# A change to a kernel

A Trainium2 kernel in Tile for eight cores. Each change is traced through the code before it is run; then its result is given, and at the end why.

## The inputs

From the reference program:

~~~python
D_MODEL = 1024
BATCH = 1
SEQ = 512
DEPTH = 1
HEAD_SIZE = 64
D_RWKV = D_MODEL
N_HEADS_RWKV = D_RWKV // HEAD_SIZE
DECAY_RANK = 64
AAA_RANK = 64
GATE_RANK = 128
VRES_RANK = 32
D_CONV = D_MODEL
CONV_WIDTH = 31
D_FF = 4 * D_MODEL
RMS_EPS = 1e-6
LN_EPS = 1e-5
GN_EPS = 64e-5
N_SHIFT = 3 * D_RWKV + DECAY_RANK + AAA_RANK + GATE_RANK
N_COLS = N_SHIFT + 2 * D_CONV + D_RWKV + D_CONV
RWKV_SPLITS = [D_RWKV, 2 * D_RWKV, 3 * D_RWKV, 3 * D_RWKV + DECAY_RANK, 3 * D_RWKV + DECAY_RANK + AAA_RANK]
kernel_name = "rwkv7_conformer_gated_hybrid"
_first_inputs = setup_float32
_narrow_inputs = setup_float32
~~~

## The kernel

This version passes the check below. Parts that the changes do not touch are left out, as marked.

~~~python
import numpy as np
from concourse import mybir
import concourse.bass as bass
import concourse.tile as tile
DT = mybir.dt
BF = DT.bfloat16
F32 = DT.float32
AF = mybir.ActivationFunctionType
OP = mybir.AluOpType
GROUPS = [list(range(8))]
SH8 = ("core_a", "core_b", "hbm")
LEVELS = (2, 4, 8, 16, 32)
CDEC = 0.6065306597126334
SHARE = {'ada2': 'xt', 'wfo': 'dg', 'hg0': 'ada1', 'hg1': 'wlo', 'zn': 'junk', 'zth': 'junk2', 'glt': 'thw', 'thr': 'L', 'thb': 'dgx', 'x1b': 'wk', 'prt00': 'wr', 'prt01': 'wv', 'prt10': 'wcb', 'prt11': 'wca', 'rcv00': 'wgc', 'rcv01': 'wgr', 'rcv10': 'zr', 'rcv11': 'MT', 'ya0': 'xt', 'ya1': 'ada1', 'xg0': 't1_3_0', 'xg1': 't1_1_0', 'x10': 't1_2_0', 'x11': 't1_0_0', 'm1t0': 't1_3_1', 'm1t1': 't1_1_1', 'fr0_0': 'Gab0', 'fr1_0': 'Gab1', 'fr2_0': 'Gak0', 'fr3_0': 'Gak1', 'fr0_1': 'R0', 'fr1_1': 'R1', 'fr2_1': 'Tm0', 'fr3_1': 'Tm1'}
def input_shard_spec():
    s = {}
    for k in ("w0", "a0", "k_k", "k_a", "gn_gain", "gn_bias", "conv_b"):
        s[k] = (None, SH8)
    s["r_k"] = (None, SH8, None)
    s["conv_w"] = (None, None, SH8)
    for k in ("w_decay_up", "w_aaa_up", "w_gate_up", "w_ff_in"):
        s[k] = (None, None, SH8)
    s["w_ff_out"] = (None, SH8, None)
    return s
def _const_table():
    p = np.arange(128)[:, None]
    m = np.arange(128)[None, :]
    cols = {}
    parts = []
    off = 0
    def add(name, a):
        nonlocal off
        a = np.asarray(a, np.float32)
        cols[name] = (off, a.shape[1])
        parts.append(a)
        off += a.shape[1]
    add("id", p == m)
    add("bones", (p // 64) == (m // 64))
    same = (p // 64) == (m // 64)
    add("mus", same & (p < m))
    add("mui", same & (p <= m))
    add("z1", (p == m) | ((p % 2 == 0) & (m == p + 1)))
    q = np.arange(64)[None, :]
    for b in (1,) + LEVELS:
        s = 2 * b * (q // b) + q % b
        add(f"pm{b}", (((p // (2 * b)) == (s // (2 * b))) & ((p // b) % 2 == 1)) | (p == s))
    add("hsel", np.concatenate([(p < 64), (p >= 64)], 1))
    add("sel", (p % 32) == (m % 32))
    return np.concatenate(parts, 1), cols
def kernel(tc, ins, outs):
    nc = tc.nc
    V, S, T, G, Q = nc.vector, nc.scalar, nc.tensor, nc.gpsimd, nc.sync
# ... lines 53 to 55 left out
    NCT = tab.shape[1]
    def tt(o, a, b, op, e=None):
        (e or V).tensor_tensor(out=o, in0=a, in1=b, op=op)
    def ts(o, a, s1, s2, o0, o1=None, e=None):
        if o1 is None:
            (e or V).tensor_scalar(out=o, in0=a, scalar1=s1, scalar2=None, op0=o0)
        else:
            (e or V).tensor_scalar(out=o, in0=a, scalar1=s1, scalar2=s2, op0=o0, op1=o1)
    def stt(o, a, s, b, o0, o1, **kw):
        V.scalar_tensor_tensor(out=o, in0=a, scalar=s, in1=b, op0=o0, op1=o1, **kw)
    act = S.activation
    pid = nc.partition_id()
    with tc.sbuf_pool(name="sb", bufs=1) as sb, \
         tc.tile_pool(name="psA", bufs=2, space=bass.MemoryType.PSUM) as psA, \
         tc.tile_pool(name="psC", bufs=1, space=bass.MemoryType.PSUM) as psC, \
         tc.tile_pool(name="psB", bufs=5, space=bass.MemoryType.PSUM) as psB:
        def st(name, shape, dt=BF):
            return sb.tile(shape, dt, name=name, tag=SHARE.get(name, name))
        def pa():
            return psA.tile([128, 512], F32, name="pa")
        def pc():
            return psC.tile([128, 512], F32, name="pc")
        def pb(dt=F32):
            return psB.tile([128, 512 if dt == F32 else 1024], dt, name="pb")
        def bcast(out, in_, **kw):
            with tc.collective(replica_groups=GROUPS, shared_outs=[out], sems=1) as cc:
                (rs,) = cc.sems
                inc = cc.remote_dma_broadcast_einops(out, in_, remote_sem=rs, **kw)
                cc.wait_inc(rs, inc, acquire=[out])
        ct = st("ct", [128, NCT])
        ada1 = st("ada1", [128, 8, 256])
        adav = ins["ada_w"][0].rearrange("(p k) n -> p k n", k=8)
        Q.dma_start(out=ada1[:], in_=adav[:, :, bass.ds(pid * 256, 256)])
        ccr = st("ccr", [128, 8])
        S.dma_start(out=ccr[:], in_=ins["c"][0].rearrange("(p k) -> p k", k=8))
        S.dma_start(out=ct[:, 0:128], in_=ctab[:, 0:128])
        rv = lambda ap: ap.rearrange("(k p) -> k p", p=128)
        rm = st("rm", [128, 128])
        V.memset(rm[:], 0.0)
        S.dma_start(out=rm[0:8, :], in_=rv(ins["norm_mix_gain"][0]))
        S.dma_start(out=rm[8:56, :], in_=rv(ins["ada_b"][0]))
        rows = st("rows", [128, 128])
        V.memset(rows[:], 0.0)
        xt = st("xt", [128, 4, 1024])
        for i in range(4):
            Q.dma_start(out=xt[:, i, :], in_=ins["x"][0, i * 128:(i + 1) * 128, :])
        Q.dma_start(out=ct[:, 128:NCT], in_=ctab[:, 128:NCT])
        for i, k in enumerate(("k_k", "w0", "a0", "k_a", "gn_gain", "gn_bias", "conv_b")):
            if i < 4:
                G.dma_start(out=rows[i:i + 1, :], in_=ins[k][:, :])
        G.dma_start(out=rows[8:11, :], in_=ins["mu_shift"][0, 0:3072].rearrange("(j n) -> j n", j=3)[:, bass.ds(pid * 128, 128)])
        G.dma_start(out=rows[11:13, :], in_=rv(ins["mu_shift"][0, 3072:3328]))
        for i, k in enumerate(("k_k", "w0", "a0", "k_a", "gn_gain", "gn_bias", "conv_b")):
            if i >= 4:
                Q.dma_start(out=rows[i:i + 1, :], in_=ins[k][:, :])
        Q.dma_start(out=rows[7:8, :], in_=ins["r_k"].rearrange("a b c -> a (b c)"))
        Q.dma_start(out=rows[13:44, :], in_=ins["conv_w"][0])
        Q.dma_start(out=rows[44:52, :], in_=rv(ins["conv_ln_gain"][0]))
        Q.dma_start(out=rows[52:60, :], in_=rv(ins["conv_ln_bias"][0]))
        Q.dma_start(out=rows[60:68, :], in_=rv(ins["norm_ffn_gain"][0]))
        def C(n):
            o, w = cols[n]
            return ct[:, o:o + w]
        ident = C("id")
        ep = st("ep", [128, 4], F32)
        for j, e in enumerate((1e-6, 64e-5, 1e-5)):
            V.memset(ep[:, j:j + 1], e)
        def lnrs(out, in_, eps_col, scale, tmp):
            act(tmp, in_, AF.Ln, scale=scale, bias=ep[0:tmp.shape[0], eps_col:eps_col + 1])
            act(out, tmp, AF.Exp, scale=-0.5)
        cth = st("cth", [128, 8])
        act(cth[:], ccr[:], AF.Tanh, scale=0.5)
        cact = st("cact", [128, 8])
        stt(cact[:], cth[:], 1.0, ccr[:], OP.add, OP.mult)
        dum = st("dum", [128, 1], F32)
        act(dum[:], ep[:, 0:1], AF.Ln)
        def modmm(w, n, name):
            ps = pb()
            for i in range(n):
                for k in range(8):
                    T.matmul(ps[:, i:i + 1], w[:, k, i * 128:(i + 1) * 128], cact[:, k:k + 1], start=(k == 0), stop=(k == 7))
            o = st(name, [128, n], F32)
            ts(o[:], ps[:, 0:n], 0.5, None, OP.mult)
            return o
        m1 = modmm(ada1, 2, "m1")
        mod = st("mod", [128, 8, 2], F32)
        bcast(mod[:], m1[:], repeat="R p f -> S p R f")
        win = ins["w_in"][0].rearrange("(k p) n -> p k n", p=128)
        def gate(t, src):
            V.tensor_copy(t, src)
        def wload(name, base, width, dyn=True, g=None):
            w = st(name, [128, 8, width])
            if g is not None:
                gate(w[:, 0, 0:1], g)
            src = win[:, :, bass.ds(pid * 128 + base, width)] if dyn else win[:, :, base:base + width]
            Q.dma_start(out=w[:], in_=src)
            return w
        wlo = wload("wlo", 3072, 256, False, g=m1[:, 0:1])
        wk = wload("wk", 1024, 128)
        wr = wload("wr", 0, 128)
        wdec = st("wdec", [128, 128])
        Q.dma_start(out=wdec[0:64, :], in_=ins["w_decay_up"][0])
        Q.dma_start(out=wdec[64:128, :], in_=ins["w_aaa_up"][0])
        wv = wload("wv", 2048, 128)
        wgu = st("wgu", [128, 128])
        Q.dma_start(out=wgu[:], in_=ins["w_gate_up"][0])
        pr = pb(BF)
        T.transpose(pr[:, 0:128], rm[:, :], ident)
        colm = st("colm", [128, 64], F32)
        V.tensor_copy(colm[:], pr[:, 0:64])
        ssx = st("ssx", [128, 4], F32)
        junk = st("junk", [128, 1024])
        junk2 = st("junk2", [128, 1024])
        lnx = st("lnx", [128, 4], F32)
        rstd = st("rstd", [128, 4], F32)
        dgx = st("dgx", [128, 4, 2, 128])
        for i in range(4):
            if i % 2 == 0:
                act(junk[:], xt[:, i, :], AF.Square, accum_out=ssx[:, i:i + 1])
            else:
                stt(junk2[:], xt[:, i, :], 1.0, xt[:, i, :], OP.mult, OP.mult, accum_out=ssx[:, i:i + 1])
                lnrs(rstd[:, i - 1:i + 1], ssx[:, i - 1:i + 1], 0, 1.0 / 1024, lnx[:, i - 1:i + 1])
                for j in (i - 1, i):
                    ts(dgx[:, j, 0, :], ident, rstd[:, j:j + 1], None, OP.mult)
                    stt(dgx[:, j, 1, :], ident, rstd[:, j:j + 1], dgx[:, j, 0, :], OP.mult, OP.subtract)
        act(dum[:], rstd[:, 0:1], AF.Tanh)
        sm = st("sm", [128, 16], F32)
        tt(sm[:], mod[:].rearrange("p a b -> p (a b)"), colm[:, 8:24], OP.add)
        gs = st("gs", [128, 8], F32)
        stt(gs[:], sm[:, 8:16], 1.0, colm[:, 0:8], OP.add, OP.mult)
        hT = st("hT", [128, 8, 514])
        V.memset(hT[:, :, 0:1], 0.0)
        for hf in range(2):
            for dp in range(4):
                ps = pb()
                for e in range(2):
                    d = 2 * dp + e
# ... lines 193 to 196 left out
                for e in range(2):
                    d = 2 * dp + e
                    o = hT[:, d, 1 + 256 * hf:257 + 256 * hf]
                    if e == 0:
                        ts(o, ps[:, 0:256], gs[:, d:d + 1], sm[:, d:d + 1], OP.mult, OP.add)
                    else:
                        act(o, ps[:, 256:512], AF.Identity, scale=gs[:, d:d + 1], bias=sm[:, d:d + 1])
        pr2 = pb(BF)
        T.transpose(pr2[:, 0:128], rows[:, :], ident)
        colv = st("colv", [128, 68], F32)
        V.tensor_copy(colv[:], pr2[:, 0:68])
        col = lambda i, n=1: colv[:, i:i + n]
        KK, W0, A0, KA, GG, GB, CB, RK, MUR, MUK, MUV, MULO, MUG = range(13)
        omu = st("omu", [128, 5], F32)
        ts(omu[:], col(MUR, 5), -1.0, 1.0, OP.mult, OP.add)
        hc = st("hc", [128, 6], F32)
        ts(hc[:, 0:3], col(W0, 3), 0.5, None, OP.mult)
        ts(hc[:, 3:4], col(KA), -0.5, 1.0, OP.mult, OP.add)
        ones = st("ones", [128, 128])
        V.memset(ones[:], 1.0)
        restart = st("restart", [128, 256], F32)
        V.memset(restart[:], 1.0)
        V.memset(restart[:].rearrange("p (a b) -> p a b", b=64)[:, :, 0:1], 0.0)
        idb = ident.unsqueeze(1).to_broadcast([128, 4, 128])
        Pz = {}
        Tm, Zm = [], []
        for hf in range(2):
# ... lines 224 to 226 left out
            Zm.append(st(f"Zm{hf}", [128, 4, 128]))
            for b in LEVELS:
                t = st(f"Pz{b}_{hf}", [128, 4, 128])
                V.tensor_copy(t[:], idb)
                Pz[hf, b] = t
        MT = st("MT", [128, 8, 128])
        V.memset(MT[:], 0.0)
        Hbd = st("Hbd", [128, 8, 128])
        V.memset(Hbd[:], 0.0)
        glu = st("glu", [128, 544])
        V.memset(glu[:, 0:32], 0.0)
        Pp = st("Pp", [128, 8, 65])
        V.memset(Pp[:, :, 0:1], 1.0)
        I32 = DT.int32
        cnt = [0]
        def rsqrt(out, x, n, parts=128):
            i = cnt[0]
            cnt[0] += 1
            y = st(f"rs_y{i}", [parts, n], F32)
            a = st(f"rs_a{i}", [parts, n], F32)
            ts(y[:].bitcast(I32), x.bitcast(I32), 1, None, OP.logical_shift_right)
            ts(y[:].bitcast(I32), y[:].bitcast(I32), -1.0, float(0x5F3759DF), OP.mult, OP.add)
            for it in range(3):
                tt(a[:], y[:], y[:], OP.mult)
                stt(a[:], a[:], -0.5, x, OP.mult, OP.mult)
                stt(out if it == 2 else y[:], a[:], 1.5, y[:], OP.add, OP.mult)
        lo = st("lo", [128, 512])
        kT = st("kT", [128, 512])
        rT = st("rT", [128, 512])
        vT = st("vT", [128, 512])
        tha = st("tha", [128, 512])
        L = st("L", [128, 512], F32)
        thw = st("thw", [128, 512], F32)
        Pm = st("Pm", [128, 512])
        PC = st("PC", [128, 8], F32)
# ... lines 262 to 265 left out
        k2 = st("k2", [128, 512])
        at = st("at", [128, 512])
        rt = st("rt", [128, 512])
        bt = st("bt", [128, 512])
        kt = st("kt", [128, 512])
# ... lines 271 to 274 left out
        v3 = lambda ap: ap.rearrange("p (a b) -> p a b", b=64)
        def rprep(hf):
            cs = slice(256 * hf, 256 * hf + 256)
            hs = slice(4 * hf, 4 * hf + 4)
            def shproj(w, c0, j, o):
                ps = pa()
                for k in range(8):
                    T.matmul(ps[:, 0:257], w[:, k, c0:c0 + 128], hT[:, k, 256 * hf:256 * hf + 257], start=(k == 0), stop=(k == 7))
                t1 = st(f"t1_{j}_{hf}", [128, 256], F32)
                act(t1[:], ps[:, 1:257], AF.Copy, scale=omu[:, j:j + 1])
                stt(o[:, cs], ps[:, 0:256], col(MUR + j), t1[:], OP.mult, OP.add)
            shproj(wlo, 0, 3, lo)
            act(lo[0:64, cs], lo[0:64, cs], AF.Tanh)
            shproj(wk, 0, 1, kT)
            zps = pb()
            T.matmul(zps[:, 0:256], wdec[0:64, :], lo[0:64, cs], start=True, stop=True)
            aps = pb()
            T.matmul(aps[:, 0:256], wdec[64:128, :], lo[64:128, cs], start=True, stop=True)
            act(thw[:, cs], zps[:, 0:256], AF.Tanh, scale=0.5, bias=hc[:, 0:1])
            ts(thw[:, cs], thw[:, cs], 1.0, None, OP.add)
            V.tensor_tensor_scan(out=L[:, cs], data0=restart[:], data1=thw[:, cs], initial=0.0, op0=OP.mult, op1=OP.add)
            act(tha[:, cs], aps[:, 0:256], AF.Tanh, scale=0.5, bias=hc[:, 1:2])
            L3 = v3(L[:, cs])
            act(Pm[:, cs], L[:, cs], AF.Exp, scale=0.5 * CDEC)
            act(Pp[:, hs, 1:65], L3, AF.Exp, scale=-0.5 * CDEC)
            act(PC[:, hs].unsqueeze(2), L3[:, :, 63:64], AF.Exp, scale=-0.5 * CDEC)
            act(ksq[:, cs], kT[:, cs], AF.Square, scale=col(KK))
            ts(kkp[:, cs], kT[:, cs], col(KK), None, OP.mult)
            stt(nb[:, cs], tha[:, cs], 1.0, kkp[:, cs], OP.add, OP.mult)
            tt(bt[:, cs], nb[:, cs], Pm[:, cs], OP.mult)
            tt(v3(at[:, cs]), v3(kkp[:, cs]), Pp[:, hs, 0:64], OP.mult)
            nps = pb()
            for i in range(2):
                o = 256 * hf + 128 * i
                T.matmul(nps[:, 2 * i:2 * i + 2], ksq[:, o:o + 128], C("hsel"), start=True, stop=True)
            ts(rnm[:, hs], nps[:, 0:4], 1e-24, -2.0, OP.max, OP.mult)
            V.reciprocal(rnm[:, hs], rnm[:, hs])
            ts(fa[:, cs], tha[:, cs], hc[:, 2:3], hc[:, 3:4], OP.mult, OP.add)
            tt(k2[:, cs], kT[:, cs], fa[:, cs], OP.mult)
            tt(kt[:, cs], k2[:, cs], Pm[:, cs], OP.mult)
            shproj(wv, 0, 2, vT)
            shproj(wr, 0, 0, rT)
            tt(v3(rt[:, cs]), v3(rT[:, cs]), Pp[:, hs, 1:65], OP.mult)
        Gab = [st(f"Gab{hf}", [128, 4, 128]) for hf in range(2)]
        Gak = [st(f"Gak{hf}", [128, 4, 128]) for hf in range(2)]
        Grb = [st(f"Grb{hf}", [128, 4, 128]) for hf in range(2)]
        Grk = [st(f"Grk{hf}", [128, 4, 128]) for hf in range(2)]
        R = [st(f"R{hf}", [128, 4, 128]) for hf in range(2)]
        W = [st(f"W{hf}", [128, 4, 128]) for hf in range(2)]
        def scores(hf, q, ob, ok, mask):
            pss = [pb(), pb()]
            for src, off in ((bt, 0), (kt, 256)):
                for i in range(2):
                    o = 256 * hf + 128 * i
                    for h in range(2):
                        T.matmul(pss[h][:, off + i * 128:off + (i + 1) * 128], src[64 * h:64 * h + 64, o:o + 128],
                                 q[64 * h:64 * h + 64, o:o + 128], start=True, stop=True)
            for h in range(2):
                for i in range(2):
                    stt(ob[:, 2 * h + i, :], pss[h][:, i * 128:(i + 1) * 128], rnm[:, 4 * hf + 2 * i + h:4 * hf + 2 * i + h + 1],
                        C(mask), OP.mult, OP.mult)
            for h in range(2):
                tt(ok[:, 2 * h:2 * h + 2, :], pss[h][:, 256:512].rearrange("p (a b) -> p a b", b=128),
                   C(mask).unsqueeze(1).to_broadcast([128, 2, 128]), OP.mult)
        def evg(t, g, b, odd):
            return t[:, g, :].rearrange("p (n two b) -> p n two b", two=2, b=b)[:, :, odd, :]
        def eva(t, b, odd):
            return t[:].rearrange("p g (n two b) -> p (g n) two b", two=2, b=b)[:, :, odd, :]
# ... lines 343 to 348 left out
        def pevac(dst, ps, b):
            tt(eva4(dst, b), ps[:, 0:256].rearrange("p (g n b) -> p g n b", g=4, b=b), mask4(b), OP.mult)
        def inverse0(hf):
            Gp = Gab[hf]
            tt(Gp[:], Gp[:], idb, OP.add)
            pp = pb()
            for g in range(4):
                T.matmul(pp[:, g * 64:(g + 1) * 64], Gp[:, g, :], ident.rearrange("p (n two) -> p n two", two=2)[:, :, 0], start=True, stop=True)
            tt(Zm[hf][:], Gp[:], C("z1").unsqueeze(1).to_broadcast([128, 4, 128]), OP.mult)
            pevac(Tm[hf], pp, 1)
        def inverse(hf, b):
            P = Pz[hf, b]
            pp = pb()
            for g in range(4):
                T.matmul(pp[:, g * 64:(g + 1) * 64], Gab[hf][:, g, :], evg(Tm[hf], g, b, 0), start=True, stop=True)
            pevac(P, pp, b)
            pt = pb()
            if b != LEVELS[-1]:
                for g in range(4):
                    T.matmul(pt[:, g * 64:(g + 1) * 64], Zm[hf][:, g, :], evg(P, g, b, 0), start=True, stop=True)
            for g in range(4):
                T.matmul(pt[:, 256 + g * 64:256 + (g + 1) * 64], P[:, g, :], evg(Zm[hf], g, b, 1), start=True, stop=True)
            if b != LEVELS[-1]:
                S.copy(eva(Tm[hf], b, 0), peva(pt[:, 0:256], b))
            if hf == 0 or b == LEVELS[-1]:
                V.tensor_copy(eva(Zm[hf], b, 1), peva(pt[:, 256:512], b))
            else:
                S.copy(eva(Zm[hf], b, 1), peva(pt[:, 256:512], b))
        def tmajor(hf):
            ps = pb(BF)
            for j, src in enumerate((vT, at, bt, kt)):
                for i in range(2):
                    T.transpose(ps[:, j * 256 + i * 128:j * 256 + (i + 1) * 128], src[:, 256 * hf + i * 128:256 * hf + (i + 1) * 128], ident)
            hs2 = slice(2 * hf, 2 * hf + 2)
            S.copy(vt[:, hs2].rearrange("p a b c -> p (a b c)"), ps[:, 0:256])
            S.copy(R[hf][:].rearrange("p (h i) c -> p i h c", h=2)[:, :, :, 0:64], ps[:, 256:512].rearrange("p (i h c) -> p i h c", i=2, h=2))
            tt(bht[:, hs2].rearrange("p a b c -> p (a b) c"), ps[:, 512:768].rearrange("p (g c) -> p g c", c=64),
               rnm[:, 4 * hf:4 * hf + 4].unsqueeze(2).to_broadcast([128, 4, 64]), OP.mult)
            S.copy(kht[:, hs2].rearrange("p a b c -> p (a b c)"), ps[:, 768:1024])
            xps = pb()
            for h in range(2):
                for i in range(2):
                    g = 2 * h + i
                    T.matmul(xps[:, g * 64:(g + 1) * 64], Gak[hf][:, g, :], vt[:, 2 * hf + i, h, :], start=True, stop=True)
            S.copy(R[hf][:, :, 64:128], v3(xps[:, 0:256]))
        N = st("N", [128, 8, 64], F32)
        Qt = st("Qt", [128, 8, 64])
        def solve(hf):
            ps = pb()
            for g in range(4):
                T.matmul(ps[:, g * 128:(g + 1) * 128], Zm[hf][:, g, :], R[hf][:, g, :], start=True, stop=True)
            S.copy(W[hf][:].rearrange("p a b -> p (a b)"), ps[:])
            w = W[hf]
            for p in range(2):
                r0 = slice(64 * p, 64 * p + 64)
                mn = pb()
                for h in range(2):
                    o0 = slice(64 * h, 64 * h + 64)
                    for i in range(2):
                        g = 2 * h + i
                        ii = 2 * hf + i
                        T.matmul(mn[o0, i * 64:(i + 1) * 64], w[r0, g, 0:64], bht[r0, ii, h, :], start=True, stop=True)
                        T.matmul(mn[o0, 128 + i * 64:128 + (i + 1) * 64], bht[r0, ii, h, :], w[r0, g, 64:128], start=True, stop=False)
                        T.matmul(mn[o0, 128 + i * 64:128 + (i + 1) * 64], kht[r0, ii, h, :], vt[r0, ii, h, :], start=False, stop=True)
                MT4 = MT[:].rearrange("p (t q) c -> p t q c", q=2)
                N4 = N[:].rearrange("p (t q) c -> p t q c", q=2)
                PC4 = PC[:].rearrange("p (t q) -> p t q", q=2)
                hs2 = slice(2 * hf, 2 * hf + 2)
                for h in range(2):
                    o0 = slice(64 * h, 64 * h + 64)
                    S.copy(MT4[o0, hs2, p, 64 * h:64 * h + 64], v3(mn[o0, 0:128]))
                tt(N4[:, hs2, p, :], v3(mn[:, 128:256]), PC4[:, hs2, p].unsqueeze(2).to_broadcast([128, 2, 64]), OP.mult)
        def qcalc(hf):
            qps = pb()
            for h in range(2):
                for i in range(2):
                    g = 2 * h + i
                    T.matmul(qps[64 * h:64 * h + 64, i * 128:(i + 1) * 128], W[hf][:, g, 0:64], Grb[hf][:, g, :], start=True, stop=True)
            tt(Qt[:, 4 * hf:4 * hf + 4, :].rearrange("p a b -> p (a b)"), qps[:, 0:256], rt[:, 256 * hf:256 * hf + 256], OP.add)
        H32 = st("H32", [128, 9, 64], F32)
        Hb = st("Hb", [128, 9, 64])
        tmp = st("tmp", [128, 8, 64], F32)
        def chain(n):
            if n == 0:
                V.tensor_copy(Hb[:, 1, :], N[:, 0, :])
                V.tensor_copy(H32[:, 1, :], N[:, 0, :])
                return
            if n < 7:
                ps = pb()
                T.matmul(ps[:, 0:64], MT[:, n, :], Hb[:, n, :], start=True, stop=True)
                stt(tmp[:, n, :], H32[:, n, :], PC[:, n:n + 1], N[:, n, :], OP.mult, OP.add)
                stt(Hb[:, n + 1, :], ps[:, 0:64], PC[:, n:n + 1], tmp[:, n, :], OP.mult, OP.add)
                stt(H32[:, n + 1, :], ps[:, 0:64], PC[:, n:n + 1], tmp[:, n, :], OP.mult, OP.add)
            for h in range(2):
                o0 = slice(64 * h, 64 * h + 64)
                S.copy(Hbd[o0, n, 64 * h:64 * h + 64], Hb[o0, n, :])
        ypt = {}
        def yintra(hf):
            yp = pb()
            ypt[hf] = yp
            for i in range(2):
                for h in range(2):
                    g = 2 * h + i
                    o = yp[:, i * 128 + 64 * h:i * 128 + 64 * h + 64]
                    T.matmul(o, Grb[hf][:, g, :], W[hf][:, g, 64:128], start=(i == 0 and h == 0), stop=False, skip_group_check=True)
                    T.matmul(o, Grk[hf][:, g, :], vt[:, 2 * hf + i, h, :], start=False, stop=False, skip_group_check=True)
        ma = [st(f"ma{hf}", [128, 8, 32]) for hf in range(2)]
        mar = [st(f"mar{hf}", [128, 8, 32]) for hf in range(2)]
        def gnorm(hf, c1, c2):
            yp = ypt[hf]
            for i in range(2):
                for p in range(2):
                    n = 4 * hf + 2 * i + p
                    if n == 0:
                        continue
                    T.matmul(yp[64 * p:64 * p + 64, i * 128:(i + 1) * 128], Qt[:, n, :], Hbd[:, n, :], start=False, stop=(i == 1 and p == 1), skip_group_check=True)
            bs = st(f"bs{hf}", [128, 4, 6], F32)
            ba = st(f"ba{hf}", [128, 4, 2], F32)
            for g in range(4):
                V.bn_stats(out=bs[:, g, :], in_=yp[:, 64 * g:64 * g + 64])
            for g in range(4):
                V.bn_aggr(out=ba[:, g, :], in_=bs[:, g, :])
            gl_ = st(f"gl{hf}", [128, 4], F32)
            gr = st(f"gr{hf}", [128, 4], F32)
            lnrs(gr[:], ba[:, :, 1], 1, 1.0, gl_[:])
            yn = st(f"yn{hf}", [128, 256])
            for g in range(4):
                ts(yn[:, 64 * g:64 * g + 64], yp[:, 64 * g:64 * g + 64], ba[:, g, 0:1], gr[:, g:g + 1], OP.subtract, OP.mult)
            tp = pb(BF)
            for i in range(2):
                T.transpose(tp[:, i * 128:(i + 1) * 128], yn[:, i * 128:(i + 1) * 128], ident)
            cs = slice(256 * hf, 256 * hf + 256)
            m1t = st(f"m1t{hf}", [128, 256], F32)
            tt(m1t[:], tp[:, 0:256], c1[:, cs], OP.mult)
            tt(ma[hf][:].rearrange("p a b -> p (a b)"), m1t[:], c2[:, cs], OP.add)
            bcast(mar[hf][:], ma[hf][:], rearrange="R p S f -> S p R f")
        rprep(0)
        scores(0, at, Gab[0], Gak[0], "mus")
        inverse0(0)
        tmajor(0)
        rprep(1)
        scores(1, at, Gab[1], Gak[1], "mus")
        inverse0(1)
        for b in LEVELS:
            inverse(0, b)
            if b == 2:
                tmajor(1)
            inverse(1, b)
            if b == 4:
                scores(0, rt, Grb[0], Grk[0], "mui")
                scores(1, rt, Grb[1], Grk[1], "mui")
        solve(0)
        qcalc(0)
        yintra(0)
        solve(1)
        for n in range(4):
            chain(n)
        qcalc(1)
        yintra(1)
        ada2 = st("ada2", [128, 8, 512])
        gate(ada2[:, 0, 0:1], hT[:, 7, 512:513])
        for j in range(2):
            Q.dma_start(out=ada2[:, 4 * j:4 * j + 4, :], in_=adav[:, 4 * j:4 * j + 4, bass.ds(pid * 512 + 2048, 512)])
        wgr = wload("wgr", 3328 + 2048, 128)
        wcb = wload("wcb", 3328 + 1024, 128)
        wca = wload("wca", 3328, 128)
        wgc = wload("wgc", 3328 + 2048 + 1024, 128)
        xo = st("xo", [64, 1024])
        for hf in range(2):
            Q.dma_start(out=xo[32 * hf:32 * hf + 32, :], in_=ins["x"][0][bass.ds(pid * 32 + 256 * hf, 32), :])
        fg = st("fg", [128, 256])
        for q in range(4):
            Q.dma_start(out=fg[32 * q:32 * q + 32, :], in_=ins["final_gain"][256 * q:256 * q + 256].unsqueeze(0).to_broadcast([32, 256]))
        wo = st("wo", [128, 16, 1024])
        for i in (4, 5, 6, 7, 0, 1, 2, 3):
            Q.dma_start(out=wo[:, 2 * i:2 * i + 2, :], in_=ins["w_out"][0, 256 * i:256 * i + 256, :].rearrange("(k p) n -> p k n", p=128))
        def proj(w, c0=0):
            ps = pc()
            for k in range(8):
                T.matmul(ps[:], w[:, k, c0:c0 + 128], hT[:, k, 1:513], start=(k == 0), stop=(k == 7))
            return ps
        ps = proj(wlo, 128)
        glt = st("glt", [128, 512], F32)
        act(glt[:], ps[:], AF.Copy, scale=omu[:, 4:5])
        gl = st("gl", [128, 512])
        stt(gl[:, 1:512], ps[:, 0:511], col(MUG), glt[:, 1:512], OP.mult, OP.add)
        V.tensor_copy(gl[:, 0:1], glt[:, 0:1])
        act(gl[:], gl[:], AF.Tanh, scale=0.5)
        ts(gl[:], gl[:], 0.5, 0.5, OP.mult, OP.add)
        ps_gr = proj(wgr)
        thr = st("thr", [128, 512], F32)
        act(thr[:], ps_gr[:], AF.Tanh, scale=0.5)
        ts(thr[:], thr[:], 0.5, 0.5, OP.mult, OP.add)
        gps = pb()
        T.matmul(gps[:], wgu[:], gl[:], start=True, stop=True)
        gg = st("gg", [128, 512], F32)
        tt(gg[:], gps[:], thr[:], OP.mult)
        rkk = st("rkk", [128, 512])
        stt(rkk[:], rT[:], col(RK), k2[:], OP.mult, OP.mult)
        bps = pb()
        T.matmul(bps[:], C("bones"), rkk[:], start=True, stop=True)
        c2 = st("c2", [128, 512], F32)
        tt(c2[:], bps[:], vT[:], OP.mult)
        stt(c2[:], c2[:], col(GB), gg[:], OP.add, OP.mult)
        c1 = gg
        ts(c1[:], gg[:], col(GG), None, OP.mult)
        dg = st("dg", [128, 31, 128])
        cwb = st("cwb", [128, 31])
        V.tensor_copy(cwb[:], col(13, 31))
        for i0, i1 in ((0, 8), (8, 16), (16, 24), (24, 31)):
            n = i1 - i0
            tt(dg[:, i0:i1, :], ident.unsqueeze(1).to_broadcast([128, n, 128]), cwb[:, i0:i1].unsqueeze(2).to_broadcast([128, n, 128]), OP.mult)
        ps_b = proj(wcb)
        thb = st("thb", [128, 512], F32)
        act(thb[:], ps_b[:], AF.Tanh, scale=0.5)
        ps_a = proj(wca)
        stt(glu[:, 30:542], thb[:], 1.0, ps_a[:], OP.add, OP.mult)
        cps = pc()
        for i in range(31):
            T.matmul(cps[:], dg[:, i, :], glu[:, i:i + 512], start=(i == 0), stop=(i == 30))
        zg = st("zg", [128, 8, 2, 2, 32])
        cperm = lambda ap: ap.rearrange("p (h s t) -> p h s t", h=2, t=32)
        zgp = lambda j: zg[:, :, j].rearrange("p s h t -> p h s t")
        act(zgp(0), cperm(cps[:]), AF.Identity, scale=0.5, bias=col(CB))
        ps_gc = proj(wgc)
        thc = st("thc", [128, 512])
        act(thc[:], ps_gc[:], AF.Tanh, scale=0.5)
        ts(zgp(1), cperm(thc[:]), 0.5, 0.5, OP.mult, OP.add)
        zr = st("zr", [128, 8, 128])
        bcast(zr[:], zg[:].rearrange("p s j h t -> p s (j h t)"), rearrange="R p S f -> S p R f")
        wfi = st("wfi", [128, 8, 512])
        gate(wfi[:, 0, 0:1], zg[:, 0, 1, 1, 0:1])
        wfv = ins["w_ff_in"][0].rearrange("(k p) n -> p k n", p=128)
        for j in range(2):
            Q.dma_start(out=wfi[:, 4 * j:4 * j + 4, :], in_=wfv[:, 4 * j:4 * j + 4, :])
        wfo = st("wfo", [128, 4, 1024])
        for j in range(2):
            Q.dma_start(out=wfo[:, 2 * j:2 * j + 2, :], in_=ins["w_ff_out"][0].rearrange("(k p) n -> p k n", p=128)[:, 2 * j:2 * j + 2, :])
        zv = zr[:, :, 0:64]
        zsq = st("zsq", [128, 8, 64])
        act(zsq[:], zv, AF.Square)
        sps = pb()
        for k in range(8):
            T.matmul(sps[:, 0:64], ones[:], zr[:, k, 0:64], start=(k == 0), stop=(k == 7))
        for k in range(8):
            T.matmul(sps[:, 64:128], ones[:], zsq[:, k, :], start=(k == 0), stop=(k == 7))
        mst = st("mst", [128, 2, 64], F32)
        ts(mst[:].rearrange("p a b -> p (a b)"), sps[:, 0:128], 1.0 / 1024, None, OP.mult)
        mean = mst[:, 0, :]
        var = st("var", [128, 64], F32)
        tt(var[:], mean, mean, OP.mult)
        stt(var[:], var[:], -1.0, mst[:, 1, :], OP.mult, OP.add)
        ts(var[:], var[:], 0.0, 1e-5, OP.max, OP.add)
        lrs = st("lrs", [128, 64], F32)
        rsqrt(lrs[:], var[:], 64)
        zn = st("zn", [128, 8, 64], F32)
        tt(zn[:], zv, mean.unsqueeze(1).to_broadcast([128, 8, 64]), OP.subtract)
        tt(zn[:], zn[:], lrs[:].unsqueeze(1).to_broadcast([128, 8, 64]), OP.mult)
        zth = st("zth", [128, 8, 64], F32)
        for k in range(8):
            ts(zn[:, k, :], zn[:, k, :], col(44 + k), col(52 + k), OP.mult, OP.add)
        act(zth[:], zn[:], AF.Tanh, scale=0.5)
        stt(zth[:], zth[:], 1.0, zn[:], OP.add, OP.mult)
        mb = st("mb", [128, 8, 64])
        stt(mb[:], zth[:], 0.5, zr[:, :, 64:128], OP.mult, OP.mult)
        m2 = modmm(ada2, 4, "m2")
        mod2 = st("mod2", [128, 8, 4], F32)
        bcast(mod2[:], m2[:], repeat="R p f -> S p R f")
        s2 = st("s2", [128, 32], F32)
        tt(s2[:], mod2[:].rearrange("p a b -> p (a b)"), colm[:, 24:56], OP.add)
        gtm, shf, scf, gtf = (s2[:, 8 * j:8 * j + 8] for j in range(4))
        gsf = st("gsf", [128, 8], F32)
        stt(gsf[:], scf, 1.0, col(60, 8), OP.add, OP.mult)
        ox = pb(BF)
        for d in range(8):
            T.transpose(ox[:, d * 64:(d + 1) * 64], xo[:, d * 128:(d + 1) * 128], ident[0:64, 0:64])
        x1b = st("x1b", [128, 8, 64], F32)
        p1 = pc()
        for d in range(8):
            for k in range(8):
                T.matmul(p1[:, d * 64:(d + 1) * 64], wo[:, 8 + k, d * 128:(d + 1) * 128], mb[:, k, :], start=(k == 0), stop=(k == 7))
        tt(x1b[:], v3(p1[:]), gtm.unsqueeze(2).to_broadcast([128, 8, 64]), OP.mult)
        tt(x1b[:], x1b[:], v3(ox[:, 0:512]), OP.add)
        gnorm(0, c1, c2)
        for n in range(4, 8):
            chain(n)
        gnorm(1, c1, c2)
        sel32 = st("sel32", [128, 128], F32)
        V.tensor_copy(sel32[:], C("sel"))
        bc3 = lambda a: a.unsqueeze(2).to_broadcast([128, 8, 32])
        x1h, x1l, hg = [], [], []
        def outproj(hf):
            p2 = pa()
            for d in range(8):
                for k in range(8):
                    T.matmul(p2[:, d * 32:(d + 1) * 32], wo[:, k, d * 128:(d + 1) * 128], mar[hf][:, k, :], start=(k == 0), stop=(k == 7))
            x1 = st(f"x1{hf}", [128, 8, 32], F32)
            tt(x1[:], p2[:, 0:256].rearrange("p (a b) -> p a b", b=32), bc3(gtm), OP.mult)
            tt(x1[:], x1[:], x1b[:, :, 32 * hf:32 * hf + 32], OP.add)
            xsq = st(f"xsq{hf}", [128, 8, 32])
            act(xsq[:], x1[:], AF.Square)
            xg = st(f"xg{hf}", [128, 8, 32], F32)
            tt(xg[:], x1[:], bc3(gsf[:]), OP.mult)
            rp = pb()
            for k in range(8):
                T.matmul(rp[:, 0:32], ones[:], xsq[:, k, :], start=(k == 0), stop=(k == 7))
            rl = st(f"rl{hf}", [128, 32], F32)
            rr = st(f"rr{hf}", [128, 32], F32)
            lnrs(rr[:], rp[:, 0:32], 0, 1.0 / 1024, rl[:])
            tt(xg[:], xg[:], rr[:].unsqueeze(1).to_broadcast([128, 8, 32]), OP.mult)
            h2 = st(f"h2{hf}", [128, 8, 32])
            tt(h2[:], xg[:], bc3(shf), OP.add)
            hgt = st(f"hg{hf}", [128, 8, 256])
            bcast(hgt[:], h2[:].rearrange("p d t -> p (d t)"), repeat="R p f -> S p R f")
            hg.append(hgt)
            xp = x1[:].rearrange("p (q j) t -> p j q t", j=2)
            a = st(f"x1h{hf}", [128, 2, 4, 32])
            S.copy(a[:], xp)
            b_ = st(f"x1l{hf}", [128, 2, 4, 32])
            tt(b_[:], xp, a[:], OP.subtract)
            x1h.append(a)
            x1l.append(b_)
        def ffn1(hf):
            ff = st(f"ff{hf}", [128, 4, 256])
            hv = hg[hf][:].rearrange("p r (k t) -> p r k t", t=32)
            for f in range(4):
                ps = pa()
                for k in range(8):
                    T.matmul(ps[:, 0:256], wfi[:, k, f * 128:(f + 1) * 128], hv[:, :, k, :], start=(k == 0), stop=(k == 7))
                rl = st(f"fr{f}_{hf}", [128, 256], F32)
                act(rl[:], ps[:, 0:256], AF.Relu)
                tt(ff[:, f, :], rl[:], rl[:], OP.mult)
            return ff
        def ffn2(hf, ff):
            rcv = []
            for j in range(2):
                prt = st(f"prt{hf}{j}", [128, 8, 4, 32])
                for q in range(4):
                    d = 2 * q + j
                    ps = pa()
                    for f in range(4):
                        T.matmul(ps[:, 0:256], wfo[:, f, d * 128:(d + 1) * 128], ff[:, f, :], start=(f == 0), stop=(f == 3))
                    pv = ps[:, 0:256].rearrange("p (s t) -> p s t", t=32)
                    if q % 2 == 0:
                        ts(prt[:, :, q, :], pv, gtf[:, d:d + 1], None, OP.mult)
                    else:
                        act(prt[:, :, q, :], pv, AF.Copy, scale=gtf[:, d:d + 1])
                rc = st(f"rcv{hf}{j}", [128, 8, 128])
                bcast(rc[:], prt[:].rearrange("p s q t -> p s (q t)"), rearrange="R p S f -> S p R f")
                rcv.append(rc)
            return rcv
        def final(hf, rcv):
            fp = pb()
            for j in range(2):
                o = fp[:, j * 128:(j + 1) * 128]
                xv = lambda t: t[hf][:, j].rearrange("p q t -> p (q t)")
                T.matmul(o, xv(x1h), ident, start=True, stop=False)
                T.matmul(o, xv(x1l), ident, start=False, stop=False)
                for r in range(8):
                    T.matmul(o, rcv[j][:, r, :], ident, start=False, stop=(r == 7))
            fj = st(f"fj{hf}", [128, 256])
            fss = st(f"fss{hf}", [128, 1], F32)
            act(fj[:], fp[:, 0:256], AF.Square, accum_out=fss[:])
            sp = pb()
            T.matmul(sp[:, 0:1], sel32[:], fss[:], start=True, stop=True)
            fl = st(f"fl{hf}", [128, 1], F32)
            fr = st(f"frs{hf}", [128, 1], F32)
            lnrs(fr[:], sp[:, 0:1], 0, 1.0 / 1024, fl[:])
            yo = st(f"yo{hf}", [128, 256])
            stt(yo[:], fp[:, 0:256], fr[:, 0:1], fg[:], OP.mult, OP.mult)
            ya = st(f"ya{hf}", [128, 8, 256])
            bcast(ya[:], yo[:], repeat="R p f -> S p R f")
            ov = outs[0][0][256 * hf:256 * hf + 256, :].rearrange("(r t) (q c) -> q t r c", t=32, c=256)
            for q in range(4):
                (Q if q % 2 == 0 else S).dma_start(out=ov[q], in_=ya[32 * q:32 * q + 32])
        outproj(0)
        ff0 = ffn1(0)
        rc0 = ffn2(0, ff0)
        outproj(1)
        ff1 = ffn1(1)
        rc1 = ffn2(1, ff1)
        final(0, rc0)
        final(1, rc1)
~~~

## The check

Each version is built for the chip and then run in the instruction-level simulator with its race detector on. The run must end, and the outputs must be finite and agree with the reference within bounds. A version can fail by a data race, a semaphore race, a deadlock, NaN or inf, wrong values, a read of memory that it has not written, or a refusal by the build. The simulator fills memory that was never written with NaN and refuses most reads of bytes that still belong to an earlier tile. Tile gives a tile its slot at its first write; tiles of one tag take their slots in the order in which the code first writes them, while other ready work may be reordered; a deadlock over slots is found when the kernel is built.

## Change 1, to the kernel above

~~~diff
--- before.py
+++ after.py
@@ -35,7 +35,7 @@
         parts.append(a)
         off += a.shape[1]
     add("id", p == m)
-    add("bones", (p // 64) == (m // 64))
+    add("bones", 0.5 * ((p // 64) == (m // 64)))
     same = (p // 64) == (m // 64)
     add("mus", same & (p < m))
     add("mui", same & (p <= m))
@@ -100,19 +100,10 @@
         for i in range(4):
             Q.dma_start(out=xt[:, i, :], in_=ins["x"][0, i * 128:(i + 1) * 128, :])
         Q.dma_start(out=ct[:, 128:NCT], in_=ctab[:, 128:NCT])
-        for i, k in enumerate(("k_k", "w0", "a0", "k_a", "gn_gain", "gn_bias", "conv_b")):
-            if i < 4:
-                G.dma_start(out=rows[i:i + 1, :], in_=ins[k][:, :])
-        G.dma_start(out=rows[8:11, :], in_=ins["mu_shift"][0, 0:3072].rearrange("(j n) -> j n", j=3)[:, bass.ds(pid * 128, 128)])
-        G.dma_start(out=rows[11:13, :], in_=rv(ins["mu_shift"][0, 3072:3328]))
-        for i, k in enumerate(("k_k", "w0", "a0", "k_a", "gn_gain", "gn_bias", "conv_b")):
-            if i >= 4:
-                Q.dma_start(out=rows[i:i + 1, :], in_=ins[k][:, :])
-        Q.dma_start(out=rows[7:8, :], in_=ins["r_k"].rearrange("a b c -> a (b c)"))
-        Q.dma_start(out=rows[13:44, :], in_=ins["conv_w"][0])
-        Q.dma_start(out=rows[44:52, :], in_=rv(ins["conv_ln_gain"][0]))
-        Q.dma_start(out=rows[52:60, :], in_=rv(ins["conv_ln_bias"][0]))
-        Q.dma_start(out=rows[60:68, :], in_=rv(ins["norm_ffn_gain"][0]))
+        for i, k in enumerate(("k_k", "w0", "a0", "k_a")):
+            G.dma_start(out=rm[56 + i:57 + i, :], in_=ins[k][:, :])
+        G.dma_start(out=rm[60:63, :], in_=ins["mu_shift"][0, 0:3072].rearrange("(j n) -> j n", j=3)[:, bass.ds(pid * 128, 128)])
+        G.dma_start(out=rm[63:65, :], in_=rv(ins["mu_shift"][0, 3072:3328]))
         def C(n):
             o, w = cols[n]
             return ct[:, o:o + w]
@@ -121,14 +112,28 @@
         for j, e in enumerate((1e-6, 64e-5, 1e-5)):
             V.memset(ep[:, j:j + 1], e)
         def lnrs(out, in_, eps_col, scale, tmp):
-            act(tmp, in_, AF.Ln, scale=scale, bias=ep[0:tmp.shape[0], eps_col:eps_col + 1])
-            act(out, tmp, AF.Exp, scale=-0.5)
+            act(tmp, in_, AF.Sqrt, scale=scale, bias=ep[0:tmp.shape[0], eps_col:eps_col + 1])
+            V.reciprocal(out, tmp)
+        I32 = DT.int32
+        cnt = [0]
+        def rsqrt(out, x, n, parts=128):
+            i = cnt[0]
+            cnt[0] += 1
+            y = st(f"rs_y{i}", [parts, n], F32)
+            a = st(f"rs_a{i}", [parts, n], F32)
+            ts(y[:].bitcast(I32), x.bitcast(I32), 1, None, OP.logical_shift_right)
+            ts(y[:].bitcast(I32), y[:].bitcast(I32), -1.0, float(0x5F3759DF), OP.mult, OP.add)
+            for it in range(2):
+                tt(a[:], y[:], y[:], OP.mult)
+                stt(a[:], a[:], -0.5, x, OP.mult, OP.mult)
+                stt(out if it == 1 else y[:], a[:], 1.5, y[:], OP.add, OP.mult)
         cth = st("cth", [128, 8])
         act(cth[:], ccr[:], AF.Tanh, scale=0.5)
         cact = st("cact", [128, 8])
         stt(cact[:], cth[:], 1.0, ccr[:], OP.add, OP.mult)
         dum = st("dum", [128, 1], F32)
-        act(dum[:], ep[:, 0:1], AF.Ln)
+        act(dum[:], cth[:, 0:1], AF.Square)
+        act(dum[:], dum[:], AF.Sqrt)
         def modmm(w, n, name):
             ps = pb()
             for i in range(n):
@@ -159,10 +164,17 @@
         wv = wload("wv", 2048, 128)
         wgu = st("wgu", [128, 128])
         Q.dma_start(out=wgu[:], in_=ins["w_gate_up"][0])
+        for i, k in enumerate(("gn_gain", "gn_bias", "conv_b")):
+            Q.dma_start(out=rows[i:i + 1, :], in_=ins[k][:, :])
+        Q.dma_start(out=rows[3:4, :], in_=ins["r_k"].rearrange("a b c -> a (b c)"))
+        Q.dma_start(out=rows[13:44, :], in_=ins["conv_w"][0])
+        Q.dma_start(out=rows[44:52, :], in_=rv(ins["conv_ln_gain"][0]))
+        Q.dma_start(out=rows[52:60, :], in_=rv(ins["conv_ln_bias"][0]))
+        Q.dma_start(out=rows[60:68, :], in_=rv(ins["norm_ffn_gain"][0]))
         pr = pb(BF)
         T.transpose(pr[:, 0:128], rm[:, :], ident)
-        colm = st("colm", [128, 64], F32)
-        V.tensor_copy(colm[:], pr[:, 0:64])
+        colm = st("colm", [128, 68], F32)
+        V.tensor_copy(colm[:], pr[:, 0:68])
         ssx = st("ssx", [128, 4], F32)
         junk = st("junk", [128, 1024])
         junk2 = st("junk2", [128, 1024])
@@ -178,7 +190,7 @@
                 for j in (i - 1, i):
                     ts(dgx[:, j, 0, :], ident, rstd[:, j:j + 1], None, OP.mult)
                     stt(dgx[:, j, 1, :], ident, rstd[:, j:j + 1], dgx[:, j, 0, :], OP.mult, OP.subtract)
-        act(dum[:], rstd[:, 0:1], AF.Tanh)
+        act(dum[:], rstd[:, 3:4], AF.Tanh)
         sm = st("sm", [128, 16], F32)
         tt(sm[:], mod[:].rearrange("p a b -> p (a b)"), colm[:, 8:24], OP.add)
         gs = st("gs", [128, 8], F32)
@@ -201,12 +213,14 @@
                         ts(o, ps[:, 0:256], gs[:, d:d + 1], sm[:, d:d + 1], OP.mult, OP.add)
                     else:
                         act(o, ps[:, 256:512], AF.Identity, scale=gs[:, d:d + 1], bias=sm[:, d:d + 1])
-        pr2 = pb(BF)
-        T.transpose(pr2[:, 0:128], rows[:, :], ident)
-        colv = st("colv", [128, 68], F32)
-        V.tensor_copy(colv[:], pr2[:, 0:68])
-        col = lambda i, n=1: colv[:, i:i + n]
-        KK, W0, A0, KA, GG, GB, CB, RK, MUR, MUK, MUV, MULO, MUG = range(13)
+        KK, W0, A0, KA, MUR, MUK, MUV, MULO, MUG = range(56, 65)
+        GG, GB, CB, RK = range(100, 104)
+        def col(i, n=1):
+            if 56 <= i < 65:
+                return colm[:, i:i + n]
+            if i >= 100:
+                i -= 100
+            return colv[:, i:i + n]
         omu = st("omu", [128, 5], F32)
         ts(omu[:], col(MUR, 5), -1.0, 1.0, OP.mult, OP.add)
         hc = st("hc", [128, 6], F32)
@@ -237,19 +251,6 @@
         V.memset(glu[:, 0:32], 0.0)
         Pp = st("Pp", [128, 8, 65])
         V.memset(Pp[:, :, 0:1], 1.0)
-        I32 = DT.int32
-        cnt = [0]
-        def rsqrt(out, x, n, parts=128):
-            i = cnt[0]
-            cnt[0] += 1
-            y = st(f"rs_y{i}", [parts, n], F32)
-            a = st(f"rs_a{i}", [parts, n], F32)
-            ts(y[:].bitcast(I32), x.bitcast(I32), 1, None, OP.logical_shift_right)
-            ts(y[:].bitcast(I32), y[:].bitcast(I32), -1.0, float(0x5F3759DF), OP.mult, OP.add)
-            for it in range(3):
-                tt(a[:], y[:], y[:], OP.mult)
-                stt(a[:], a[:], -0.5, x, OP.mult, OP.mult)
-                stt(out if it == 2 else y[:], a[:], 1.5, y[:], OP.add, OP.mult)
         lo = st("lo", [128, 512])
         kT = st("kT", [128, 512])
         rT = st("rT", [128, 512])
@@ -455,6 +456,7 @@
         ma = [st(f"ma{hf}", [128, 8, 32]) for hf in range(2)]
         mar = [st(f"mar{hf}", [128, 8, 32]) for hf in range(2)]
         def gnorm(hf, c1, c2):
+            yintra(hf)
             yp = ypt[hf]
             for i in range(2):
                 for p in range(2):
@@ -470,7 +472,8 @@
                 V.bn_aggr(out=ba[:, g, :], in_=bs[:, g, :])
             gl_ = st(f"gl{hf}", [128, 4], F32)
             gr = st(f"gr{hf}", [128, 4], F32)
-            lnrs(gr[:], ba[:, :, 1], 1, 1.0, gl_[:])
+            ts(gl_[:], ba[:, :, 1], 64e-5, None, OP.add)
+            rsqrt(gr[:], gl_[:], 4)
             yn = st(f"yn{hf}", [128, 256])
             for g in range(4):
                 ts(yn[:, 64 * g:64 * g + 64], yp[:, 64 * g:64 * g + 64], ba[:, g, 0:1], gr[:, g:g + 1], OP.subtract, OP.mult)
@@ -482,29 +485,24 @@
             tt(m1t[:], tp[:, 0:256], c1[:, cs], OP.mult)
             tt(ma[hf][:].rearrange("p a b -> p (a b)"), m1t[:], c2[:, cs], OP.add)
             bcast(mar[hf][:], ma[hf][:], rearrange="R p S f -> S p R f")
-        rprep(0)
-        scores(0, at, Gab[0], Gak[0], "mus")
-        inverse0(0)
-        tmajor(0)
-        rprep(1)
-        scores(1, at, Gab[1], Gak[1], "mus")
-        inverse0(1)
-        for b in LEVELS:
-            inverse(0, b)
-            if b == 2:
-                tmajor(1)
-            inverse(1, b)
-            if b == 4:
-                scores(0, rt, Grb[0], Grk[0], "mui")
-                scores(1, rt, Grb[1], Grk[1], "mui")
-        solve(0)
-        qcalc(0)
-        yintra(0)
-        solve(1)
-        for n in range(4):
-            chain(n)
-        qcalc(1)
-        yintra(1)
+        for hf in range(2):
+            rprep(hf)
+            scores(hf, at, Gab[hf], Gak[hf], "mus")
+            inverse0(hf)
+            for b in LEVELS:
+                inverse(hf, b)
+                if b == 2:
+                    tmajor(hf)
+                if b == 4:
+                    scores(hf, rt, Grb[hf], Grk[hf], "mui")
+            solve(hf)
+            for n in range(4 * hf, 4 * hf + 4):
+                chain(n)
+            qcalc(hf)
+        pr2 = pb(BF)
+        T.transpose(pr2[:, 0:128], rows[:, :], ident)
+        colv = st("colv", [128, 68], F32)
+        V.tensor_copy(colv[:], pr2[:, 0:68])
         ada2 = st("ada2", [128, 8, 512])
         gate(ada2[:, 0, 0:1], hT[:, 7, 512:513])
         for j in range(2):
@@ -538,26 +536,42 @@
         ps_gr = proj(wgr)
         thr = st("thr", [128, 512], F32)
         act(thr[:], ps_gr[:], AF.Tanh, scale=0.5)
-        ts(thr[:], thr[:], 0.5, 0.5, OP.mult, OP.add)
         gps = pb()
         T.matmul(gps[:], wgu[:], gl[:], start=True, stop=True)
         gg = st("gg", [128, 512], F32)
-        tt(gg[:], gps[:], thr[:], OP.mult)
+        stt(gg[:], thr[:], 1.0, gps[:], OP.add, OP.mult)
+        hg2 = st("hg2", [128, 2], F32)
+        ts(hg2[:], col(GG, 2), 0.5, None, OP.mult)
         rkk = st("rkk", [128, 512])
         stt(rkk[:], rT[:], col(RK), k2[:], OP.mult, OP.mult)
         bps = pb()
         T.matmul(bps[:], C("bones"), rkk[:], start=True, stop=True)
         c2 = st("c2", [128, 512], F32)
         tt(c2[:], bps[:], vT[:], OP.mult)
-        stt(c2[:], c2[:], col(GB), gg[:], OP.add, OP.mult)
+        stt(c2[:], c2[:], hg2[:, 1:2], gg[:], OP.add, OP.mult)
         c1 = gg
-        ts(c1[:], gg[:], col(GG), None, OP.mult)
+        ts(c1[:], gg[:], hg2[:, 0:1], None, OP.mult)
+        gnorm(0, c1, c2)
+        gnorm(1, c1, c2)
+        m2 = modmm(ada2, 4, "m2")
+        mod2 = st("mod2", [128, 8, 4], F32)
+        bcast(mod2[:], m2[:], repeat="R p f -> S p R f")
+        s2 = st("s2", [128, 32], F32)
+        tt(s2[:], mod2[:].rearrange("p a b -> p (a b)"), colm[:, 24:56], OP.add)
+        gtm, shf, scf, gtf = (s2[:, 8 * j:8 * j + 8] for j in range(4))
+        gsf = st("gsf", [128, 8], F32)
+        stt(gsf[:], scf, 1.0, col(160, 8), OP.add, OP.mult)
+        ox = pb(BF)
+        for d in range(8):
+            T.transpose(ox[:, d * 64:(d + 1) * 64], xo[:, d * 128:(d + 1) * 128], ident[0:64, 0:64])
+        oxs = st("oxs", [128, 8, 64])
+        S.copy(oxs[:].rearrange("p a b -> p (a b)"), ox[:, 0:512])
         dg = st("dg", [128, 31, 128])
         cwb = st("cwb", [128, 31])
         V.tensor_copy(cwb[:], col(13, 31))
         for i0, i1 in ((0, 8), (8, 16), (16, 24), (24, 31)):
             n = i1 - i0
-            tt(dg[:, i0:i1, :], ident.unsqueeze(1).to_broadcast([128, n, 128]), cwb[:, i0:i1].unsqueeze(2).to_broadcast([128, n, 128]), OP.mult)
+            tt(dg[:, i0:i1, :], ident.unsqueeze(1).to_broadcast([128, n, 128]), cwb[:, i0:i1].unsqueeze(2).to_broadcast([128, n, 128]), OP.mult, e=G)
         ps_b = proj(wcb)
         thb = st("thb", [128, 512], F32)
         act(thb[:], ps_b[:], AF.Tanh, scale=0.5)
@@ -577,7 +591,7 @@
         zr = st("zr", [128, 8, 128])
         bcast(zr[:], zg[:].rearrange("p s j h t -> p s (j h t)"), rearrange="R p S f -> S p R f")
         wfi = st("wfi", [128, 8, 512])
-        gate(wfi[:, 0, 0:1], zg[:, 0, 1, 1, 0:1])
+        gate(wfi[:, 0, 0:1], glu[:, 30:31])
         wfv = ins["w_ff_in"][0].rearrange("(k p) n -> p k n", p=128)
         for j in range(2):
             Q.dma_start(out=wfi[:, 4 * j:4 * j + 4, :], in_=wfv[:, 4 * j:4 * j + 4, :])
@@ -609,30 +623,17 @@
             ts(zn[:, k, :], zn[:, k, :], col(44 + k), col(52 + k), OP.mult, OP.add)
         act(zth[:], zn[:], AF.Tanh, scale=0.5)
         stt(zth[:], zth[:], 1.0, zn[:], OP.add, OP.mult)
+        act(dum[:], zth[:, 0, 0:1], AF.Square)
+        act(dum[:], dum[:], AF.Sqrt)
         mb = st("mb", [128, 8, 64])
         stt(mb[:], zth[:], 0.5, zr[:, :, 64:128], OP.mult, OP.mult)
-        m2 = modmm(ada2, 4, "m2")
-        mod2 = st("mod2", [128, 8, 4], F32)
-        bcast(mod2[:], m2[:], repeat="R p f -> S p R f")
-        s2 = st("s2", [128, 32], F32)
-        tt(s2[:], mod2[:].rearrange("p a b -> p (a b)"), colm[:, 24:56], OP.add)
-        gtm, shf, scf, gtf = (s2[:, 8 * j:8 * j + 8] for j in range(4))
-        gsf = st("gsf", [128, 8], F32)
-        stt(gsf[:], scf, 1.0, col(60, 8), OP.add, OP.mult)
-        ox = pb(BF)
-        for d in range(8):
-            T.transpose(ox[:, d * 64:(d + 1) * 64], xo[:, d * 128:(d + 1) * 128], ident[0:64, 0:64])
         x1b = st("x1b", [128, 8, 64], F32)
         p1 = pc()
         for d in range(8):
             for k in range(8):
                 T.matmul(p1[:, d * 64:(d + 1) * 64], wo[:, 8 + k, d * 128:(d + 1) * 128], mb[:, k, :], start=(k == 0), stop=(k == 7))
         tt(x1b[:], v3(p1[:]), gtm.unsqueeze(2).to_broadcast([128, 8, 64]), OP.mult)
-        tt(x1b[:], x1b[:], v3(ox[:, 0:512]), OP.add)
-        gnorm(0, c1, c2)
-        for n in range(4, 8):
-            chain(n)
-        gnorm(1, c1, c2)
+        tt(x1b[:], x1b[:], oxs[:], OP.add)
         sel32 = st("sel32", [128, 128], F32)
         V.tensor_copy(sel32[:], C("sel"))
         bc3 = lambda a: a.unsqueeze(2).to_broadcast([128, 8, 32])
@@ -675,9 +676,7 @@
                 ps = pa()
                 for k in range(8):
                     T.matmul(ps[:, 0:256], wfi[:, k, f * 128:(f + 1) * 128], hv[:, :, k, :], start=(k == 0), stop=(k == 7))
-                rl = st(f"fr{f}_{hf}", [128, 256], F32)
-                act(rl[:], ps[:, 0:256], AF.Relu)
-                tt(ff[:, f, :], rl[:], rl[:], OP.mult)
+                stt(ff[:, f, :], ps[:, 0:256], 0.0, ps[:, 0:256], OP.max, OP.mult)
             return ff
         def ffn2(hf, ff):
             rcv = []
@@ -722,9 +721,9 @@
             for q in range(4):
                 (Q if q % 2 == 0 else S).dma_start(out=ov[q], in_=ya[32 * q:32 * q + 32])
         outproj(0)
+        outproj(1)
         ff0 = ffn1(0)
         rc0 = ffn2(0, ff0)
-        outproj(1)
         ff1 = ffn1(1)
         rc1 = ffn2(1, ff1)
         final(0, rc0)
~~~

### Trace

1. The diff, hunk by hunk.
- `bones` scaled by 0.5 in `ct`.
- The `rows` loads are removed. `k_k, w0, a0, k_a` go to `rm[56:60]` and `mu_shift` to `rm[60:65]`.
- `lnrs` becomes Sqrt plus `V.reciprocal`; `rsqrt` moves up and loses one iteration; `dum` warm-ups change.
- `rows[0:4]` and `rows[13:68]` are loaded later; `colm` widens to 68 columns.
- The `dum` Tanh warm-up now reads `rstd[:, 3:4]`.
- `col` becomes a function that picks `colm` or `colv`; the index constants are renumbered.
- `gnorm` calls `yintra` and uses `rsqrt`.
- The order of `rprep ... chain` becomes one half after the other; `colv` is built after it.
- The gate arithmetic uses `thr+1` and a new `hg2`.
- `gnorm`, the `m2` block, `ox` and a new `oxs` move ahead of `dg`; `dg` is built on GpSimd.
- The `wfi` gate reads `glu`; two `dum` acts are added; the old `m2`, `ox` and `gnorm` places are removed.
- `ffn1` uses one `stt` with both tensors in PSUM.
- `outproj(1)` moves before `ffn1(0)`.

2. `bones`. A boolean array times 0.5 is a float table, so `add` accepts it. Does the gate still agree? Before: `(bonus + GB) * gps * (0.5*thr + 0.5)`. After: `bps` gives 0.5 bonus, `hg2[:, 1:2]` gives 0.5 GB, and `gg` is `(thr + 1) * gps`. The product is equal. `c1` is `gg` times 0.5 GG, also equal. `hg2` is written by `ts(hg2[:], col(GG, 2), 0.5, None, OP.mult)` before its reads, and the name is not a key of `SHARE`.

3. Rows of `rm`. `V.memset(rm[:], 0.0)` covers 128 rows before the DMAs. The loop writes rows 56, 57, 58, 59. The `mu_shift` loads write 60..62 and 63..64. The transpose turns these into `colm` columns 56..64, inside 68. So `KK, W0, A0, KA` are 56..59 and `MUR..MUG` 60..64. `col(MUR, 5)` starts at 60 and gives `colm[:, 60:65]`. `col(W0, 3)` gives 57..59, which are w0, a0, k_a, as `hc` needs. All written before the copy into `colm`.

4. Rows of `rows`. Rows 0..2 hold gn_gain, gn_bias, conv_b; row 3 holds r_k; 13..43 conv_w; 44..51 conv_ln_gain; 52..59 conv_ln_bias; 60..67 norm_ffn_gain. Rows 4..12 are zero from the memset. `GG, GB, CB, RK` are 100..103 and map to `colv` 0..3. `col(160, 8)` maps to `colv[:, 60:68]`, norm_ffn_gain, correct. `col(13, 31)` has i = 13, outside 56..64, and gives `colv[:, 13:44]`, correct.

5. The remaining calls of `col` with raw numbers: `ts(zn[:, k, :], zn[:, k, :], col(44 + k), col(52 + k), OP.mult, OP.add)`. Which tile does each trip get? For k = 0, `col(44)` and `col(52)` are both `colv`, correct. For k = 3, `col(47)` and `col(55)` are `colv`. For k = 4, `col(48)` is `colv`, but `col(56)` meets `if 56 <= i < 65: return colm[:, i:i + n]`, so the bias is `colm[:, 56]`, which is k_k. For k = 5, 6, 7 the biases are `colm` 57, 58, 59: w0, a0, k_a. The conv_ln_bias columns sit in `colv[:, 56:60]`, which nothing reads. Half of the conv channels therefore get another parameter's per-core slice as their LayerNorm bias. The operands are finite, [128, 1] fp32 and legal, so nothing stops the run.

6. Does that reach the output? `zn` goes through `zth` and `mb` into the `wo[:, 8 + k, ...]` matmul, then `x1b`, then the residual. is followed by the bias being added to the normalised values after `col(44 + k)` has scaled them, so a k_k or w0 value in its place shifts four of the eight channel blocks. The input values are not printed; the parameters are distinct ones, so agreement would need them to coincide.

7. `lnrs`. `act(..., AF.Sqrt, scale, bias=ep)` then a VectorE reciprocal: arguments are mean squares plus a positive epsilon, so no zero divisor. The `dum` Sqrt follows a Square, so it is never negative. `rsqrt` with two iterations leaves an error of about 5e-6, small against bf16. `gl_` is written by `ts` before `rsqrt` reads it.

8. The half-by-half order. For hf = 0, `chain(0..3)` reads `MT[:, n]`, `N[:, n]`, `PC[:, n]` for n up to 3, all from `solve(0)` and `rprep(0)`. `chain(3)` writes `Hb[:, 4]` and `H32[:, 4]`. For hf = 1, `chain(4)` reads those; `chain(7)` only copies `Hb[:, 7]`, written by `chain(6)`. `Hbd` 1..7 is filled before `gnorm`; n = 0 is skipped there. `tmajor(hf)` runs at b == 2, `scores` for `Grb` at b == 4, both before `solve`, `qcalc` and `yintra`. Closed.

9. `yintra` inside `gnorm`. The matmul with `start=(i == 0 and h == 0)` clears the bank's bits, and the later ones find them clear and overwrite, then accumulate. This is the idiom the Trainium skill's PSUM page allows: `first_mm` once, disjoint columns. `Qt` matmuls cover 64 output partitions, two quadrants whose columns were already written. Closed.

10. Slots. `m1t0` uses tag `t1_3_1` and `m1t1` uses `t1_1_1`; `rprep(1)` writes and reads those before `gnorm(0)`. `glt` and `thr` follow both halves of `thw` and `L`. `hg1` takes `wlo` after `proj(wlo, 128)`, and `outproj(1)` needs only `mar[1]`, `x1b` and `wo`. `wfo` follows `dg`, read by the `cps` matmuls. In `pb`, `ox` is now released by `S.copy` into `oxs` promptly, so at most `yp` and `tp` overlap in a `gnorm`. No circular wait is seen.

11. `dg` on GpSimd. Inputs `ident` and `cwb` and output are SBUF, so no PSUM operand. `wfi` gating on `glu[:, 30:31]` reads a column that the `glu` stt writes. New space is `oxs` 1 KiB plus a few bytes; the sum is skipped.

12. `ffn1`: `stt(ff[:, f, :], ps[:, 0:256], 0.0, ps[:, 0:256], OP.max, OP.mult)`. Both tensor inputs are PSUM. The Trainium skill's PSUM page says that a VectorE instruction may take at most one tensor input from PSUM, and that a second one is read as zeros with no error. By that rule `ff` is 0 and the FFN contributes nothing: again finite and wrong. A builder refusal is possible, but no printed line shows one.

13. Weighing. The bias mix-up of step 5 holds on every schedule and stands whatever the simulator does with step 12. Step 12 points to wrong values too under the stated hardware behaviour, with a build refusal as the lesser alternative. No deadlock, race or unwritten read was found. The forecast is finite outputs that disagree with the reference, first from `col(52 + k)` for k = 4..7.

Verdict before the run: it gives wrong values (chance of passing: 6 in 100).

### Result

The version was refused by the build.

~~~text
AssertionError: scalar_tensor_tensor: in0 and in1 cannot both be in PSUM; an instruction reads at most one non-scalar input from PSUM (copy one to SBUF first)
~~~

## Trying a fix

Step 12 found this fault: in0 and in1 of the message's scalar_tensor_tensor are both `ps[:, 0:256]` in `ffn1`. One SBUF copy has to carry the ReLU. Step 5's slip is mended too: `col(52 + k)` needs the `colv` indices above 100.

~~~diff
--- before.py
+++ after.py
@@ -621,5 +621,5 @@
         zth = st("zth", [128, 8, 64], F32)
         for k in range(8):
-            ts(zn[:, k, :], zn[:, k, :], col(44 + k), col(52 + k), OP.mult, OP.add)
+            ts(zn[:, k, :], zn[:, k, :], col(144 + k), col(152 + k), OP.mult, OP.add)
         act(zth[:], zn[:], AF.Tanh, scale=0.5)
         stt(zth[:], zth[:], 1.0, zn[:], OP.add, OP.mult)
@@ -677,5 +677,7 @@
                 for k in range(8):
                     T.matmul(ps[:, 0:256], wfi[:, k, f * 128:(f + 1) * 128], hv[:, :, k, :], start=(k == 0), stop=(k == 7))
-                stt(ff[:, f, :], ps[:, 0:256], 0.0, ps[:, 0:256], OP.max, OP.mult)
+                rl = st(f"fr{f}_{hf}", [128, 256], F32)
+                act(rl[:], ps[:, 0:256], AF.Relu)
+                tt(ff[:, f, :], rl[:], rl[:], OP.mult)
             return ff
         def ffn2(hf, ff):
~~~

The square now reads only `rl` in SBUF. The `fr` tiles take the 1 KiB slots of `Gab`, `Gak`, `R` and `Tm`, whose last reads come before `ffn1`. Indices 144..151 and 152..159 give `colv` 44..51 and 52..59. The refusal came before slot allocation, so the extra 1 KiB of `oxs`, the new order of `gnorm` and the broadcasts are still untested; no cycle among them is visible, which favours a pass. Chance of passing: 85 in 100.

The patched version passed the check.

The patched version passes the check, with finite outputs within bounds; it was not run on a chip. The patch cures the fault. It gives up the fused ReLU and square of `ffn1`, and the rest of the change stays. The SBUF copy did not have to carry the ReLU, as the try says: by the rule, the fused `stt` with one input from a plain SBUF copy and the other from `ps` would also be legal, though no run tested that form. No run tested the `col(152 + k)` hunk alone, so its need rests on the code. The forecast's 1 KiB for the `Tm` slots guesses at a left-out line.

## Why change 1 failed

The rule that decides the case is that a VectorE instruction takes at most one non-scalar input from PSUM. It stands in the message and on the Trainium skill's PSUM page. Before the change, `act(rl[:], ps[:, 0:256], AF.Relu)` was the only reader of the PSUM tile and wrote the SBUF tile `rl`, so the square `tt(ff[:, f, :], rl[:], rl[:], OP.mult)` had no PSUM input.

On a chip. The build refuses this version, so no program exists and nothing reaches a chip.

The trace in hindsight. Step 12 found the line and the rule, then forecast values where the build refuses: "By that rule `ff` is 0 and the FFN contributes nothing: again finite and wrong." It granted only that a builder refusal was possible. The operands are fixed when the kernel is traced, so the illegal pair was visible to the builder, and a refusal comes before any value exists.

Step 13 kept the refusal as the lesser alternative and ranked a value fault first. Its forecast of finite outputs that disagree with the reference fails, since a refused build yields no values, from the bias mix-up or from `ffn1`. Step 10 also lists too little when it says that `outproj(1)` needs only `mar[1]`, `x1b` and `wo`: it reads `gtm`, `gsf`, `shf` and `ones` as well, which are all written before it. The check's own list, which includes a refusal by the build, and the PSUM declaration of `psA` gave reason to weigh the refusal more heavily, though no line printed before the run said that the builder checks the pair.

Step 5's fault is real in the code: for k = 4 to 7, `col(52 + k)` gives `colm[:, 56]` to `colm[:, 59]`. The patched version removes it with `col(152 + k)`; the wrong values themselves were never run. The patched version also bears out that no deadlock or race among the reordered parts stood in the way.

To carry over. When a change fuses a PSUM evacuation into a two-tensor VectorE instruction, check the memory space of both tensor inputs, and rank an operand pair that breaks a stated rule and is fixed at build time ahead of any fault in values.
